# A change to a kernel

A Trainium2 kernel in raw Bass. Each change is traced through the code before it is run; then its result is given, and at the end why.

## The inputs

From the reference program:

~~~python
D_MODEL = 1024
BATCH = 1
SEQ = 256
DEPTH = 2
CTX_LEN = 256
GRID_W = 64
FN_GROUPS = 4
FN_GROUP_DIM = 128
FN_WIDTH = FN_GROUPS * FN_GROUP_DIM
DA_HEADS = 4
DA_HEAD_DIM = 64
DA_V_DIM = 2 * DA_HEAD_DIM
DA_QK_WIDTH = DA_HEADS * 2 * DA_HEAD_DIM
DA_V_WIDTH = DA_HEADS * DA_V_DIM
DA_Q_BLOCK = 128
NA_HEADS = 8
NA_HEAD_DIM = 64
NA_WIDTH = NA_HEADS * NA_HEAD_DIM
NA_ROWS = 8
NA_COLS = 16
NA_Q_BLOCK_W = 16
NA_K_BLOCK_W = 32
ROPE_THETA = 10000.0
ROPE_AXIS_DIM = DA_HEAD_DIM // 2
N_BRANCH = 3
PROJ_SPLITS = (
    FN_WIDTH,
    FN_WIDTH + DA_QK_WIDTH,
    FN_WIDTH + 2 * DA_QK_WIDTH,
    FN_WIDTH + 2 * DA_QK_WIDTH + DA_V_WIDTH,
    FN_WIDTH + 2 * DA_QK_WIDTH + DA_V_WIDTH + NA_WIDTH,
    FN_WIDTH + 2 * DA_QK_WIDTH + DA_V_WIDTH + 2 * NA_WIDTH,
    FN_WIDTH + 2 * DA_QK_WIDTH + DA_V_WIDTH + 3 * NA_WIDTH,
)
PROJ_WIDTH = PROJ_SPLITS[-1] + N_BRANCH * D_MODEL
D_FF = 2816
CONV_W = 3
N_MOD = 6
NORM_EPS = 1e-6
SUBLN_EPS = 1e-5
NEG_INF = -1e30
def setup_inputs(seed=0):
    out = dict(first_inputs(seed))
    for name, value in second_inputs(seed + 1).items():
        if name != "x":
            out[name + "_2"] = value
    return out
def setup_inputs(seed=0):
    import zlib
    import numpy as np
    out = dict(_drawn_inputs(seed))
    spreads = {}
    factors = {'g_mix': 8.0,
     'g_ffn': 5.57,
     'b_gate': 8.0,
     'lam': 3.034,
     'subln_g': 8.0,
     'rpb': 8.0,
     'conv_b': 5.706,
     'ffn1_norm_2': 4.843,
     'mix_norm_2': 3.89,
     'ffn2_norm_2': 6.025,
     'kv_norm_2': 8.0,
     'nsa_k_norm_2': 8.0,
     'cmp_pos_k_2': 8.0,
     'cmp_pos_v_2': 24.592,
     'nsa_q_norm_2': 8.0}
    for name, (base, spread) in spreads.items():
        noise = np.random.default_rng([zlib.crc32(name.encode()), seed]).standard_normal(out[name].shape)
        drawn = base * np.exp(spread * noise) if base else spread * noise
        out[name] = __import__('jax').numpy.asarray(drawn.astype(out[name].dtype))
    for name, factor in factors.items():
        out[name] = (out[name] * factor).astype(out[name].dtype)
    return out
~~~

## The kernel

This version passes the check below. Parts that the changes do not touch are left out, as marked.

~~~python
import itertools
import math
import numpy as np
import concourse.bass as bass
from concourse import mybir
from contextlib import ExitStack
F32 = mybir.dt.float32
F32R = mybir.dt.float32r
ALU = mybir.AluOpType
ACT = mybir.ActivationFunctionType
AX = mybir.AxisListType
NR = 3
# ... lines 13 to 27 left out
NSM = _at
# ... lines 29 to 45 left out
    def up(self, sem, *names):
        self.count[sem] = self.count.get(sem, 0) + 1
        for name in names:
            self.when[name] = (self.sems[sem], self.count[sem])
        return self.sems[sem]
    def landed(self, name, sem, value):
        self.when[name] = (sem, value)
    def at(self, *name):
        return self.when[name] if self.whole else self.when.get(name, (None, 0))
# ... lines 55 to 57 left out
    def wait_ge(self, sem, value):
        if value > self.done.get(id(sem), 0):
            self.done[id(sem)] = value
            self.eng.wait_ge(sem, value)
class Blank:
# ... lines 63 to 65 left out
    tensor_copy = tensor_reduce = reciprocal = memset = dma_start = then_inc = wait_ge = add_instruction = _same
class Slot:
    def __init__(self, i, was):
        self.i, self.was = i, was
class Ring:
    def __init__(self, plan, n, was=()):
        self.plan, self.free, self.i = plan, [list(was) for _ in range(n)], 0
    def take(self):
        while all(f is None for f in self.free):
            assert self.plan.put_off, "ring held"
            self.plan.tick()
        n = len(self.free)
        while self.free[self.i % n] is None:
            self.i += 1
        s = Slot(self.i % n, self.free[self.i % n])
        self.i += 1
        self.free[s.i] = None
        return s
    def give(self, slot, *names):
        self.free[slot.i] = list(names)
class Step:
    def __init__(self, kind, id=(), n=0, b=None, t=None, g=None, p=None, c=0, x=None):
        self.kind, self.id, self.n, self.b, self.t, self.g, self.p, self.c, self.x = kind, id, n, b, t, g, p, c, x
class Gemm:
    def __init__(self, name, kt, T, src, ready, ev, x=None):
        self.name, self.kt, self.T, self.src, self.ready, self.ev, self.x = name, kt, T, src, ready, ev, x
class Slab:
    def __init__(self, j, w, k0, kt, c0, cols, cuts):
        self.j, self.w, self.k0, self.kt, self.c0, self.cols, self.cuts = j, w, k0, kt, c0, cols, cuts
        self.first = None
class Piece:
    def __init__(self, p, slab, cut):
        self.p, self.slab, self.cut, self.kt = p, slab, cut, cut[1] - cut[0]
class Plan:
# ... lines 100 to 105 stand in the diff
        self.pieces = []
        for s in slabs or []:
            s.first = len(self.pieces)
            self.pieces += [Piece(len(self.pieces) + i, s, cut) for i, cut in enumerate(s.cuts)]
        self.every()
    def add(self, kind, *a, **kw):
        self.steps.append(Step(kind, *a, **kw))
# ... lines 113 to 116 left out
    def later(self, ticks, f):
        self.put_off.append(f if ticks == 1 else lambda: self.later(ticks - 1, f))
# ... lines 119 to 122 left out
        while j not in have:
# ... lines 124 to 150 left out
    def run_units(self, units, first):
        for u in units:
            self.tick()
            first(u)
            yield
    def slab(self, w, k0, kt, c0, cols, cuts=()):
        j = len(self.slabs)
        s = self.known[j] if self.known else Slab(j, w, k0, kt, c0, cols, list(cuts))
# ... lines 159 to 180 stand in the diff
            if lead and c == 0:
                yield from self.lead(g, s, (0, 1), hook)
                continue
            for j in range(width // 128):
# ... lines 185 to 191 left out
                self.evac(g, n, b, hook)
                if fine or j == width // 128 - 1:
                    yield
    def lead(self, g, s, ns, hook=None):
        ps, bs = [self.piece(s, j) for j in range(2)], [self.banks.take() for _ in range(2)]
# ... lines 197 to 202 stand in the diff
    def evac(self, g, n, b, hook=None):
        t = None
        if g.ev == "gate":
            t = self.gts.take()
            g.x[2].append(t)
        elif g.ev in ("y", "y0"):
# ... lines 209 to 225 left out
        elif g.ev in ("key", "nsq"):
            self.head_norm_rope((g.name, n), g.ev, b, 256, 128, g.x)
        else:
            self.banks.give(b, ("ev", g.name, n))
# ... lines 230 to 235 stand in the diff
            ps = [self.piece(s, 0), self.piece(s, 1)]
            for i, tt in enumerate(tiles):
# ... lines 238 to 279 left out
        id = (g.name, n)
# ... lines 281 to 283 left out
            def add():
                m1, m2 = self.tmps.take(), self.tmps.take()
                self.add("rope_add", id, n=n, b=b, g=g, t=(m1, m2))
                self.banks.give(b, ("rope_sin",) + id)
                self.tmps.give(m1, ("rope",) + id)
                self.tmps.give(m2, ("rope",) + id)
            self.put_off.append(add)
        self.put_off.append(rotate)
    def subln(self, l, h, T):
        q = self.sqs.take()
        self.add("sub_sq", (l, h), n=T, t=q)
        def sums():
# ... lines 296 to 298 left out
            def scale():
# ... lines 300 to 306 left out
    def head_norm_rope(self, id, kind, ps, T, rows, x):
# ... lines 308 to 314 left out
        def sums():
# ... lines 316 to 318 left out
            def scale():
# ... lines 320 to 331 left out
                    def add():
                        if own:
                            self.add("hn_add", id, n=(T, rows), b=b2, t=(y, own), x=(kind, x))
                            self.banks.give(b2, ("hn_sin",) + id)
                            self.hn.give(y, ("hn_cos",) + id, ("hn_turn",) + id)
                            self.sqs.give(own, ("hn",) + id)
                            return
                        m2 = self.tmps.take()
                        self.add("hn_add", id, n=(T, rows), b=b2, t=(y, m2), x=(kind, x))
                        self.banks.give(b2, ("hn_sin",) + id)
                        self.hn.give(y, ("hn",) + id)
                        self.tmps.give(m2, ("hn",) + id)
# ... lines 344 to 347 left out
    def layer(self, l, nrm):
        T = 512 if l == 0 else 256
# ... lines 350 to 471 left out
        nrm.split(b, T, [("G2", l, 0, (l, 3)), ("G2", l, 1, (l, 3))], T)
        self.mark(f"ffn{l}")
        self.wide = Ring(self, 12)
        self.root_was = [("nmul", b, 7)]
# ... lines 476 to 478 left out
        return nrm
# ... lines 480 to 485 stand in the diff
                store = []
# ... lines 487 to 509 left out
                for j in range(2):
                    self.add("pair", (name, h0 + j), n=base + a0 + j, t=(store[j], store[2 + j]), g=g, x=ci)
                    self.wide.give(store[j], ("pair", name, h0 + j))
                    if store[2 + j] is not store[j]:
# ... lines 514 to 519 stand in the diff
                s = self.slab(w_down, chunks[ci][0], kt, c * 512, 512, [(0, kt, 0, 256), (0, kt, 256, 512)])
                for j in range(4):
# ... lines 522 to 549 left out
        self.root_was = [("root_mul", f"f{i}{l}", 21)]
        yield from self.ffn(f"f{i}{l}", (f"f{i}_in", l), (f"f{i}_out", l), 256, ready, "up_glu", "res_half", (mark, norm), nrm)
    def every(self):
# ... lines 553 to 570 left out
        T = 256
# ... lines 572 to 614 left out
        self.root_was = [("ev", ("sbk", 3), 1), ("ev", ("sbq", 3), 1), ("root_turn", "mix_norm0")]
# ... lines 616 to 683 left out
        was = [f for _ in range(4) for f in self.tmps.take().was]
# ... lines 685 to 738 left out
        self.root_was = [("ns_graw",)] + [("hn_root", ("nsq", 3), i) for i in range(2)]
        nrm = EarlyNorm(self, "ffn2_norm1", "ffn2_norm1")
        self.finish(self.gemm(("nsa_out",), ("nsa_out", 0), 0, 1024, T, ("B", 0), lambda k: ("nso", k // 2), "res_add", hook=nrm, lead=True), False)
        self.finish(self.swiglu(2, 1, "ffn2_norm1", None, "f21"))
        self.add("store")
# ... lines 744 to 751 stand in the diff
    def sum(self):
        if self.square is None:
            return
        plan, (q, k) = self.plan, self.square
        self.square = None
        if self.b is None:
            self.b = plan.banks.take()
# ... lines 759 to 765 stand in the diff
    def split(self, name, T, segs, W, a0=0):
# ... lines 767 to 772 stand in the diff
            m = plan.tmps.take()
            plan.add("nmul", (name, self.name), n=k, t=m, x=(segs[:max(1, W // 256)], W, a0))
            def f(k=k, m=m):
                plan.add("nlow", (name,), n=k, t=m, x=(W, a0))
                plan.tmps.give(m, ("xlo", name, k))
            low.append(f)
            if k > 1:
                low[k - 2]()
            if k == 5:
                plan.ahead(3)
        low[6]()
        low[7]()
        plan.ahead()
        plan.rs_was = [("nmul", name, 7)]
# ... lines 787 to 817 stand in the diff
        self.m, self.dram, self.ev = m, dram, events
        self.FF = m["F"][:, :, :].rearrange("p a b -> p (a b)")
        self.YY = m["Y"][:, :, :].rearrange("p a b -> p (a b)")
        FF, YY = self.FF, self.YY
# ... lines 822 to 841 left out
    def bank(self, s):
        return self.m["banks"][s.i]
    def tmp(self, s):
        return self.m["TMP"][:, s.i, :]
    def sq(self, s):
        return self.m["SQ"][:, s.i, :]
# ... lines 848 to 854 left out
        at = 4096 + (2 * g + i // 2) * 256 + qt * 128
        return self.FF[i % 2 * 64:i % 2 * 64 + 64, at:at + 128]
    def nq2(self, g, j, qt):
        at = 4096 + (2 * g + j) * 256 + qt * 128
# ... lines 859 to 870 left out
        at = 36 * (u % 2) + 12 * what
# ... lines 872 to 876 left out
    def bias(self, qt):
# ... lines 878 to 888 left out
        where, at = src
# ... lines 890 to 898 left out
    def gain(self, seg, k):
# ... lines 900 to 902 left out
    def head(self, kind, x, id, rows):
# ... lines 904 to 906 left out
        gain = self.sm("k_norm", x, 1) if kind == "key" else self.m["LM"][:, 2:3]
        return gain, self.cx(O2, "cos2"), self.cx(O2, "sin2"), self.cx(O2, "rot2"), self.cc("bones")
def sync_program(sp, on, c, plan):
    up, at = c.ev.up, c.ev.at
    for s in plan.slabs:
        if s.j >= NR:
            old = plan.slabs[s.j - NR]
            on.wait_ge(*(at("lo", old.first + len(old.cuts) - 1) if old.cuts else at("used_raw", old.j)))
# ... lines 915 to 919 left out
    sp.dma_start(c.dram["out"], c.m["H"][:, :, 0:256]).then_inc(c.m["outsem"], 16)
    on.wait_ge(c.m["outsem"], 16)
def pool_program(pool, on, c, plan):
    up, at = c.ev.up, c.ev.at
    side = [0]
    AH, AL, BI, CX, H, dram = c.m["AH"], c.m["AL"], c.m["BI"], c.m["CX"], c.m["H"], c.dram
# ... lines 926 to 930 left out
    for s in plan.steps:
        if s.kind == "load":
            name = s.id[0]
            if name in ("consts2", "consts3"):
                on.wait_ge(*at("mark", "pe", "first"))
                on.wait_ge(*at("mark", "dve", "first"))
# ... lines 937 to 954 left out
        elif s.kind == "sqadd":
# ... lines 956 to 960 left out
            pool.tensor_tensor(acc, acc, c.sq(s.t)[:, 0:s.x], ALU.add).then_inc(up("sums", ("sqadd", name, i)), 1)
        elif s.kind == "root_mul":
            x = c.glu(s.t)
            on.wait_ge(*at("rs", s.x))
            on.wait_ge(*at("glu_silu", *s.id))
            pool.tensor_tensor(x, x, c.m["RS"][:, 0:256], ALU.mult).then_inc(up("rooted", ("root_mul",) + s.id), 1)
        elif s.kind == "hn_turn" and s.x[0] == "nsq":
# ... lines 968 to 971 left out
            pool.tensor_tensor(c.sq(s.p)[:, 0:256], c.hn(s.t), cos, ALU.mult).then_inc(up("pooled", ("hn_cos",) + s.id), 1)
# ... lines 973 to 994 left out
def tensor_program(pe, on, c, plan):
    up, at = c.ev.up, c.ev.at
    ident, ones = c.cc("ident"), c.cc("ones")
    F, FF, BI, TMP, RS = c.m["F"], c.FF, c.m["BI"], c.m["TMP"], c.m["RS"]
    SC = c.m["SC"]
    for s in plan.steps:
        kind, id = s.kind, s.id
# ... lines 1002 to 1066 left out
        elif kind == "ada_turn":
# ... lines 1068 to 1072 left out
            for j in range(4):
                t = pe.matmul(c.bank(s.b)[:, 2 * j:2 * j + 2], c.sq(s.t)[:, j * 128:j * 128 + 128], c.m["ST"][:, 28:30], start=True, stop=True)
            t.then_inc(up("acc", ("ada_turn",) + id), 1)
        elif kind == "sqsum":
            i, k = s.n
            if i == 0:
                for f in s.b.was:
# ... lines 1080 to 1086 stand in the diff
                on.wait_ge(*at(*f))
            on.wait_ge(*at("sqadd", id[0], 6))
            pe.matmul(c.bank(s.b)[:, 0:s.x], ones, c.gt(s.t[0])[:, 0:s.x], start=True, stop=False)
            on.wait_ge(*at("xsq", id[0], 7))
            pe.matmul(c.bank(s.b)[:, 0:s.x], ones, c.sq(s.t[1])[:, 0:s.x], start=False, stop=True).then_inc(
                up("acc", ("xsum", id[0])), 1)
        elif kind == "root_turn":
            for f in s.b.was:
                on.wait_ge(*at(*f))
            on.wait_ge(*at("rs", id[0]))
# ... lines 1097 to 1099 left out
        elif kind == "lam":
# ... lines 1101 to 1105 left out
            pe.matmul(c.bank(s.b)[:, 0:2], ones[0:64, :], c.m["ST"][0:64, at_:at_ + 2], start=True, stop=True).then_inc(
# ... lines 1107 to 1176 left out
        elif kind == "sub_sum":
# ... lines 1178 to 1180 left out
            pe.matmul(c.bank(s.b)[:, 0:s.n], ones, c.sq(s.t)[:, 0:s.n], start=True, stop=True).then_inc(
# ... lines 1182 to 1263 left out
        elif kind == "hn_sum":
# ... lines 1265 to 1268 left out
            pe.matmul(c.bank(s.b)[0:rows, 0:T], c.head(*s.x, id, rows)[4], c.sq(s.t)[0:rows, 0:T], start=True, stop=True).then_inc(
# ... lines 1270 to 1325 left out
        elif kind == "ns_t":
# ... lines 1327 to 1334 left out
            for kb in range(2):
                for odd in range(2):
                    k = (2 * half + kb) * 128
                    to = (2 * kb + odd) * 128
# ... lines 1339 to 1370 left out
def scalar_program(act, on, c, plan, nc):
    up, at = c.ev.up, c.ev.at
    m = c.m
    F, FF, ST, EPS, H, AH, BH, Y, RS, LM = m["F"], c.FF, m["ST"], m["EPS"], m["H"], m["AH"], m["BH"], m["Y"], m["RS"], m["LM"]
    BI = m["BI"]
    for s in plan.steps:
# ... lines 1377 to 1383 stand in the diff
                on.wait_ge(*at("wdone", p.p - NW))
            on.wait_ge(*at("raw", p.slab.j))
# ... lines 1386 to 1392 left out
        elif kind == "ada_rows":
# ... lines 1394 to 1396 left out
            act.activation(c.sq(s.t), c.bank(s.b)[:, :], ACT.Copy).then_inc(up("acted", ("ada_rows",) + id), 1)
        elif kind == "sq":
            T, first, after = s.x
            if first:
                act.add_instruction(mybir.InstLoadActFuncSet(name=nc.get_next_instruction_name(), act_func_set_id=6, ins=[], outs=[]))
                if id[0] == "mix0":
                    on.wait_ge(*at("side", "xT"))
# ... lines 1404 to 1410 stand in the diff
            on.wait_ge(*at(*after))
            on.wait_ge(*at("mark", "pe", "A" + name))
            act.activation(AH[:, k, 0:256], H[:, k, 0:256], ACT.Identity, scale=c.gain((gain,), k)).then_inc(
                up("acted", ("xhi",) + id), 1)
        elif kind == "xsq":
# ... lines 1416 to 1422 stand in the diff
            q, x = c.sq(s.t) if i else c.gt(s.b), H[:, s.n, 0:256]
            if first:
                act.activation(q[:, 256:512], x, ACT.Square, scale=c.gain((first,), s.n))
            act.activation(q[:, 0:256], x, ACT.Square).then_inc(up("acted", ("xsq",) + id), 1)
        elif kind == "xroot":
            name, = id
            was, first = s.x
# ... lines 1430 to 1442 stand in the diff
                on.wait_ge(*at(*f))
            on.wait_ge(*at("eps"))
            r = RS[:, 0:s.n]
            act.activation(r, c.bank(s.b)[:, 0:s.n], ACT.Ln, bias=EPS[:, 0:1], scale=1.0 / 1024).then_inc(
                up("acted", ("sd", id[0])), 1)
            on.wait_ge(*at("sd", id[0]))
            act.activation(r, r, ACT.Exp, scale=-0.5).then_inc(up("acted", ("rs", id[0])), 1)
        elif kind == "nmul":
# ... lines 1451 to 1454 left out
            if len(segs[0]) > 1:
                for i, seg in enumerate(segs):
                    t = act.activation(x[:, i * 256:i * 256 + 256], x[:, i * 256:i * 256 + 256], ACT.Identity,
                                       bias=c.mod(seg[3][0], seg[3][1], k, seg[2]))
                t.then_inc(up("acted", ("shift", name, k)), 1)
                on.wait_ge(*at("shift", name, k))
            act.activation(AH[:, k, a0:a0 + W], x[:, 0:W], ACT.Copy).then_inc(up("acted", ("xhi", name, k)), 1)
        elif kind == "lam":
            on.wait_ge(*at("lam_sum", *id))
            act.activation(ST[:, 22 + 4 * id[0]:24 + 4 * id[0]], c.bank(s.b)[:, 0:2], ACT.Exp).then_inc(up("acted", ("lam_exp",) + id), 1)
        elif kind == "ev":
            g, n, T = s.g, s.n, s.g.T
            b, ev = c.bank(s.b), s.g.ev
            if ev == "gate":
# ... lines 1469 to 1473 left out
                act.activation(c.gt(s.t)[:, 0:T], b[:, 0:T], ACT.Tanh, bias=c.sm(f"b_gate{l}", n0 + n, 1), scale=0.5).then_inc(
# ... lines 1475 to 1481 left out
            elif ev == "rope":
                l, base, i0, scale, n_all = g.x
                on.wait_ge(*at("acc", g.name, n))
                on.wait_ge(*at("mark", "pe", f"dft{l}"))
                act.activation(F[:, base + i0 + n, 0:n_all], b[:, 0:n_all], ACT.Copy, scale=scale).then_inc(
# ... lines 1487 to 1492 left out
            elif ev == "naq":
# ... lines 1494 to 1497 left out
                act.activation(F[:, i0 + n, 0:T], b[:, 0:T], ACT.Copy, scale=0.125).then_inc(up("acted", ("ev", g.name, n)), 1)
            elif ev == "up_conv":
# ... lines 1500 to 1504 left out
                act.activation(c.wide(s.t, g), b[:, 0:T], ACT.Identity, bias=c.sm(f"conv_b{l}", n, 1),
                               scale=c.sm(f"conv_w{l}", 44 + n, 1)).then_inc(up("acted", ("upa", g.name, n)), 1)
# ... lines 1507 to 1509 left out
            elif ev == "sbv":
# ... lines 1511 to 1514 left out
                act.activation(FF[:, 4096 + tt * 1024 + c0:4096 + tt * 1024 + c0 + 256], b[:, 0:256], ACT.Identity,
                               scale=LM[:, 16 + tt:17 + tt]).then_inc(
# ... lines 1517 to 1539 left out
        elif kind == "pT":
# ... lines 1541 to 1543 left out
            act.activation(c.sq(s.t)[:, 0:s.n * 128], c.bank(s.b)[:, 0:s.n * 128], ACT.Copy).then_inc(up("acted", ("pT",) + id), 1)
# ... lines 1545 to 1548 left out
        elif kind == "sub_sq":
# ... lines 1550 to 1553 left out
            act.activation(c.sq(s.t)[:, 0:s.n], c.q(h)[:, 0:s.n], ACT.Square).then_inc(up("acted", ("sub_sq",) + id), 1)
        elif kind == "sub_scale":
# ... lines 1556 to 1560 left out
            act.activation(r, c.bank(s.b)[:, 0:s.n], ACT.Ln, bias=EPS[:, 1:2], scale=1.0 / 128).then_inc(up("acted", ("sub_sd",) + id), 1)
            on.wait_ge(*at("sub_sd", *id))
            act.activation(r, r, ACT.Exp, scale=-0.5).then_inc(up("acted", ("sub_rs",) + id), 1)
            on.wait_ge(*at("sub_mul", *id))
            act.activation(BH[:, 4 + h, 0:s.n], c.tmp(s.t)[:, 0:s.n], ACT.Copy).then_inc(up("acted", ("db_hi",) + id), 1)
# ... lines 1566 to 1578 left out
        elif kind == "yh":
# ... lines 1580 to 1582 left out
            act.activation(BH[:, k, 0:s.n], Y[:, k, 0:s.n], ACT.Copy, scale=0.5).then_inc(up("acted", ("yh_hi",) + id), 1)
# ... lines 1584 to 1600 left out
        elif kind == "sb1":
# ... lines 1602 to 1609 left out
            for odd, h in enumerate(heads):
                on.wait_ge(*at("sb_abs", h))
                act.activation(e[odd], e[odd], ACT.Exp, scale=-1.0).then_inc(up("acted", ("sb_exp", h)), 1)
            for odd, h in enumerate(heads):
                on.wait_ge(*at("sb_exp", h))
                act.activation(e[odd], e[odd], ACT.Ln, bias=1.0).then_inc(up("acted", ("sb_ln", h)), 1)
        elif kind == "sb2":
# ... lines 1617 to 1619 left out
            act.activation(ls, ls, ACT.Exp).then_inc(up("acted", ("sb_wexp", h)), 1)
# ... lines 1621 to 1629 left out
        elif kind == "hn_sq":
# ... lines 1631 to 1637 left out
            act.activation(c.sq(s.t)[0:rows, 0:T], x[0:rows, 0:T], ACT.Square).then_inc(up("acted", ("hn_sq",) + id), 1)
        elif kind == "hn_scale":
# ... lines 1640 to 1644 left out
            if s.x[0] == "nsq":
                act.activation(r, c.bank(s.b)[:, 0:T], ACT.Ln, bias=EPS[:, 0:1], scale=1.0 / 64).then_inc(up("acted", ("hn_sd",) + id), 1)
                on.wait_ge(*at("hn_sd", *id))
                act.activation(r, r, ACT.Exp, scale=-0.5).then_inc(up("acted", ("hn_rs",) + id), 1)
            else:
                act.activation(r, c.bank(s.b)[0:rows, 0:T], ACT.Sqrt, bias=EPS[0:rows, 0:1], scale=1.0 / 64).then_inc(
                    up("acted", ("hn_sd",) + id), 1)
        elif kind == "ns_gturn":
            on.wait_ge(*at("ns_gturn"))
            on.wait_ge(*at("mark", "pe", "nsa"))
            act.activation(BI[:, 768:864], c.bank(s.b)[:, 0:96], ACT.Exp, scale=-1.0).then_inc(up("acted", ("ns_gate_exp",)), 1)
        elif kind == "ns_cs":
            u, = id
            on.wait_ge(*at("ns_cb", u))
            act.activation(c.prob_c(s.t), c.prob_c(s.t), ACT.Exp).then_inc(up("acted", ("ns_pc", u)), 1)
# ... lines 1660 to 1684 left out
def vector_program(dve, on, c, plan):
    up, at = c.ev.up, c.ev.at
    m = c.m
    F, FF, ST, EPS, H, Y, RS, LM, MOD = m["F"], c.FF, m["ST"], m["EPS"], m["H"], m["Y"], m["RS"], m["LM"], m["MOD"]
    AH, AL, BH, BL, TMP, BI = m["AH"], m["AL"], m["BH"], m["BL"], m["TMP"], m["BI"]
# ... lines 1690 to 1694 left out
        return ap[:, 0:384].rearrange("p (a b) -> p a b", a=3)[:, 0:3:2, :]
    for s in plan.steps:
# ... lines 1697 to 1703 stand in the diff
            dve.tensor_tensor(c.part("WL", p), c.raw(p.slab)[:, k0:k1, c0:c1], c.part("WH", p).bitcast(F32), ALU.subtract).then_inc(
                up("lo", ("lo", p.p)), 1)
        elif kind == "start":
            dve.memset(EPS[:, 0:1], 1e-6)
            dve.memset(EPS[:, 1:2], 1e-5).then_inc(up("vec", ("eps",)), 1)
# ... lines 1709 to 1717 left out
            dve.tensor_reduce(ST[:, 28:30], strips, AX.X, ALU.add).then_inc(up("vec", ("sel",)), 1)
        elif kind == "ada_turn":
            l, n = id
            bias = c.sm(f"b_ada{l}", n, 4)[:, :, None].to_broadcast([128, 4, 2])
# ... lines 1722 to 1725 left out
            dve.tensor_tensor(x, o, bias, ALU.add).then_inc(up("vec", ("ada_add",) + id), 1)
            for first, dst, g in ((8, m["G1"], "g_mix"), (32, m["G2"], "g_ffn")):
                if first <= n < first + 8:
                    on.wait_ge(*at("ada_add", *id))
                    for q in range(2):
                        stt(dst[:, l, n - first:n - first + 4, q], MOD[:, l, n:n + 4, q], 1.0, c.sm(f"{g}{l}", n - first, 4),
                            ALU.add, ALU.mult).then_inc(up("vec", ("ada_gain",) + id), 1)
        elif kind == "xlow":
            name, k = id
# ... lines 1735 to 1757 stand in the diff
        elif kind == "nmul":
            name, k, (segs, W, a0) = id[0], s.n, s.x
            on.wait_ge(*at("rs", id[1]))
            for f in s.t.was:
                on.wait_ge(*at(*f))
            for i, seg in enumerate(segs):
                cols = slice(i * 256, i * 256 + 256)
                t = stt(c.tmp(s.t)[:, cols], H[:, k, cols], c.gain(seg, k), RS[:, cols], ALU.mult, ALU.mult)
            t.then_inc(up("vec", ("nmul", name, k)), 1)
        elif kind == "nlow":
            W, a0 = s.x
            on.wait_ge(*at("xhi", id[0], s.n))
            dve.tensor_tensor(AL[:, s.n, a0:a0 + W], c.tmp(s.t)[:, 0:W], AH[:, s.n, a0:a0 + W].bitcast(F32), ALU.subtract).then_inc(
# ... lines 1771 to 1776 left out
            dve.tensor_tensor(ST[0:64, a:a + 2], lv[:, :, 0], lv[:, :, 1], ALU.mult).then_inc(up("vec", ("lam_pp", l)), 1)
# ... lines 1778 to 1785 left out
            dve.tensor_copy(c.YF[:, tt, g, :], c.bank(s.b)[:, 0:256]).then_inc(up("vec", ("tok",) + id), 1)
# ... lines 1787 to 1800 left out
            dve.tensor_tensor(x, m1, m2, ALU.add).then_inc(up("vec", ("rope",) + id), 1)
# ... lines 1802 to 1814 left out
        elif kind == "da2":
            col, n, p0, p1 = 4 * s.x, s.n, c.tmp(s.t[0]), c.tmp(s.t[1])
            on.wait_ge(*at("prob", *id, 1))
            dve.reciprocal(ST[:, 8 + col:12 + col], ST[:, col:col + 4]).then_inc(up("vec", ("da_rec",) + id), 1)
# ... lines 1819 to 1827 left out
        elif kind == "sub_scale":
# ... lines 1829 to 1832 left out
            stt(c.tmp(s.t)[:, 0:s.n], c.q(h)[:, 0:s.n], LM[:, 1:2], RS[:, 0:s.n], ALU.mult, ALU.mult).then_inc(
                up("vec", ("sub_mul",) + id), 1)
            on.wait_ge(*at("db_hi", *id))
            dve.tensor_tensor(BL[:, 4 + h, 0:s.n], c.tmp(s.t)[:, 0:s.n], BH[:, 4 + h, 0:s.n].bitcast(F32), ALU.subtract).then_inc(
                up("vec", ("db",) + id), 1)
        elif kind == "na1":
# ... lines 1839 to 1841 left out
            for odd in range(2):
                b, col = c.bank(s.b[odd]), 4 * (at_ % 2) + 2 * odd
                on.wait_ge(*at("score", "na", *id, odd))
                if qt < 2:
                    on.wait_ge(*at("side", "bias", l, i, qt))
                    dve.tensor_tensor(b[:, 0:256], b[:, 0:256], c.bias(qt)[:, odd, :], ALU.add).then_inc(
# ... lines 1848 to 1853 left out
        elif kind == "na2":
            col = 4 * (s.x % 2)
            on.wait_ge(*at("prob", "na", *id, 1))
            dve.reciprocal(ST[:, 8 + col:12 + col], ST[:, col:col + 4]).then_inc(up("vec", ("na_rec",) + id), 1)
# ... lines 1858 to 1872 left out
        elif kind == "ev":
# ... lines 1874 to 1885 left out
                    dve.tensor_tensor(y, y, gt, ALU.add).then_inc(up("vec", ("y", g.name, n)), 1)
# ... lines 1887 to 1891 left out
                dve.tensor_copy(F[:, 4 + i0 + n, :], b[:, :]).then_inc(up("vec", ("ev", g.name, n)), 1)
# ... lines 1893 to 1911 left out
            elif ev == "up_glu" and n < 22:
# ... lines 1913 to 1915 left out
                on.wait_ge(*at("rs", g.x[4]))
                for f in s.t.was:
                    on.wait_ge(*at(*f))
                dve.tensor_tensor(c.glu(s.t), b[:, 0:256], RS[:, 0:256], ALU.mult).then_inc(up("vec", ("ev", g.name, n)), 1)
# ... lines 1920 to 1923 left out
                dve.tensor_tensor(x, x, b[:, 0:256], ALU.mult).then_inc(up("vec", ("ev", g.name, n)), 1)
# ... lines 1925 to 1933 left out
                dve.tensor_tensor(x, b[:, 0:256], x, ALU.add).then_inc(up("vec", ("ev", g.name, n)), 1)
            elif ev in ("sbq", "sbk"):
# ... lines 1936 to 1938 left out
                on.wait_ge(*at("rs", "mix_norm0"))
                stt(FF[:, at_:at_ + 256], b[:, 0:256], 1.0 if ev == "sbk" else 0.125, RS[:, 0:256], ALU.mult, ALU.mult).then_inc(
# ... lines 1941 to 1945 left out
                dve.tensor_copy(c.X2[g.x][64:128, 2 * n + 1, 0:255], b[64:128, 1:256]).then_inc(up("vec", ("ev", g.name, n)), 1)
# ... lines 1947 to 1953 left out
                dve.tensor_tensor(x, x, c.wide(s.t[1], g), ALU.mult).then_inc(up("vec", ("pair_mul",) + id), 1)
            on.wait_ge(*at("pair_hi", *id))
            dve.tensor_tensor(BL[:, s.n, 0:T], x, BH[:, s.n, 0:T].bitcast(F32), ALU.subtract).then_inc(up("vec", ("pair",) + id), 1)
        elif kind == "final":
            on.wait_ge(*at("rs1", "ffn1_norm0"))
# ... lines 1959 to 1972 left out
                dve.tensor_tensor(L, ls, z, ALU.subtract).then_inc(up("vec", ("sb_L", h)), 1)
# ... lines 1974 to 1977 left out
                dve.tensor_tensor(ends(L), ends(L), past2, ALU.mult).then_inc(up("vec", ("sb_past", h)), 1)
# ... lines 1979 to 1982 left out
            dve.tensor_tensor(ls, c.bank(s.b)[:, 0:384], ls, ALU.add).then_inc(up("vec", ("sb_sum", h)), 1)
            on.wait_ge(*at("sb_wexp", h))
            dve.tensor_tensor(ends(ls), ends(ls), past2, ALU.mult).then_inc(up("vec", ("sb_w", h)), 1)
# ... lines 1986 to 2004 left out
            dve.tensor_copy(FF[0:15, 3192:3448], c.bank(s.b)[0:15, 0:256]).then_inc(up("vec", ("vcmp",)), 1)
# ... lines 2006 to 2010 left out
            dve.tensor_tensor(c.hn(s.t), c.bank(s.b)[:, 0:256], RS[:, 0:256], ALU.mult).then_inc(up("vec", ("hn_root",) + id), 1)
# ... lines 2012 to 2029 left out
            dve.tensor_tensor(c.sq(s.t[1])[:, 256:512], c.bank(s.b)[:, 0:256], sin, ALU.mult).then_inc(up("vec", ("hn_sin",) + id), 1)
# ... lines 2031 to 2039 left out
            dve.tensor_tensor(a, a, cos, ALU.mult).then_inc(up("vec", ("hn_sin",) + id), 1)
# ... lines 2041 to 2068 left out
            dve.tensor_scalar(BI[:, 768:864], BI[:, 768:864], 1.0, None, ALU.add).then_inc(up("vec", ("ns_gate_sum1",)), 1)
# ... lines 2070 to 2080 left out
            dve.tensor_tensor(s3, s3, mask, ALU.add).then_inc(up("vec", ("ns_cm", u)), 1)
            on.wait_ge(*at("ns_cm", u))
            dve.tensor_reduce(top, s3, AX.X, ALU.max, negate=True).then_inc(up("vec", ("ns_cx", u)), 1)
# ... lines 2084 to 2103 left out
                dve.tensor_reduce(total[:, 0:12:3], pc, AX.X, ALU.add).then_inc(up("vec", ("ns_ct", u)), 1)
# ... lines 2105 to 2112 left out
            dve.tensor_tensor(w3, w3, gate, ALU.mult).then_inc(up("vec", ("ns_w", u, j)), 1)
            on.wait_ge(*at("ns_w", u, j))
            x = c.prob(s.t[0], 0)[:, nk:2 * nk]
            dve.tensor_scalar(x, x, w[:, 2:3], None, ALU.mult).then_inc(up("vec", ("ns_sc_win0", u, j)), 1)
# ... lines 2117 to 2131 left out
            dve.tensor_copy(c.turned_c(), c.bank(s.b)[0:15, :]).then_inc(up("vec", ("ns_pcT", u)), 1)
# ... lines 2133 to 2144 left out
def build(nc, dram):
    ctx = ExitStack()
    with ctx:
# ... lines 2148 to 2151 left out
        mem = dict(H=sb("H", [128, 8, 512]), AH=sb("AH", [128, 8, 512], F32R), AL=sb("AL", [128, 8, 512], F32R),
                   BH=sb("BH", [128, 8, 512], F32R), BL=sb("BL", [128, 8, 512], F32R), Y=sb("Y", [128, 8, 512]),
                   F=sb("F", [128, 12, 512]), TMP=sb("TMP", [128, 4, 512]), SQ=sb("SQ", [128, 2, 512]), GT=sb("GT", [128, 2, 512]),
                   RS=sb("RS", [128, 512]), BI=sb("BI", [128, 1024]), PV=sb("PV", [128, NSM]),
# ... lines 2156 to 2160 left out
        mem["banks"] = [ctx.enter_context(nc.psum_tensor(f"PS{i}", [128, 512], F32)) for i in range(8)]
# ... lines 2162 to 2165 left out
        plan = Plan(Plan(None).slabs)
# ... lines 2167 to 2274 left out
def kernel(**inputs):
# ... lines 2276 to 2281 left out
    for name, v in host.items():
        arrays[f"in_{name}"] = v
        dram[name] = nc.dram_tensor(f"in_{name}", v.shape, F32, kind="ExternalInput").ap()
    dram["out"] = nc.dram_tensor("out_0", (128, 8, 256), F32, kind="ExternalOutput").ap()
# ... lines 2286 to 2289 left out
~~~

## The check

Each version is built for the chip and then run in the instruction-level simulator with its race detector on. The run must end, and the outputs must be finite and agree with the reference within bounds. A version can fail by a data race, a semaphore race, a deadlock, NaN or inf, wrong values, a read of memory that it has not written, or a refusal by the build. The simulator fills memory that was never written with NaN and refuses most reads of bytes that still belong to an earlier tile.

## Change 1, to the kernel above

~~~diff
--- before.py
+++ after.py
@@ -100,6 +100,7 @@
     def __init__(self, slabs):
         self.known, self.slabs, self.steps, self.put_off = slabs, [], [], []
         self.banks = Ring(self, 8)
+        self.rounded, self.lag = [], False
         self.tmps, self.sqs, self.gts = Ring(self, 4), Ring(self, 2), Ring(self, 2)
         self.rs_was, self.hn_was = [], []
         self.held, self.next_piece, self.used_raw = [False] * NW, 0, set()
@@ -159,22 +160,34 @@
         self.slabs.append(s)
         return s
     def ahead(self, most=NW):
+        self.low_parts()
         while sum(self.held) < most and self.next_piece < len(self.pieces) and not self.held[self.next_piece % NW]:
             p = self.pieces[self.next_piece]
             if any(not s.cuts and s.j not in self.used_raw for s in self.known[:max(0, p.slab.j - NR + 1)]):
                 break
             self.held[p.p % NW] = True
-            self.add("split", p=p)
+            self.add("split_hi", p=p)
+            self.rounded.append(p)
             self.next_piece += 1
+        if not self.lag:
+            self.low_parts()
+    def low_parts(self):
+        for p in self.rounded:
+            self.add("split_lo", p=p)
+        self.rounded = []
     def piece(self, s, i):
         if not self.known:
             return Piece(0, s, s.cuts[i])
         self.ahead()
-        return self.pieces[s.first + i]
+        p = self.pieces[s.first + i]
+        if p in self.rounded:
+            self.low_parts()
+        return p
     def done(self, p):
         self.held[p.p % NW] = False
     def gemm(self, name, w, col0, ncols, T, src, ready, ev, kt=8, k0=0, width=256, fine=True, x=None, hook=None, lead=False):
         g = Gemm(name, kt, T, src, ready, ev, x)
+        self.lag = hook is not None
         for c in range(0, ncols, width):
             per = PIECE // (kt * 128)
             s = self.slab(w, k0, kt, col0 + c, width, [(0, kt, i * 128, (i + per) * 128) for i in range(0, width // 128, per)])
@@ -197,6 +210,8 @@
         self.add("mm_lead", n=ns, b=bs, g=g, p=ps)
         for j in range(2):
             self.done(ps[j])
+        self.ahead()
+        for j in range(2):
             self.tick()
             self.evac(g, ns[j], bs[j], hook)
             yield
@@ -230,6 +245,7 @@
         if hook:
             hook.add(n, ("ev", g.name, n))
     def gemm_tok(self, name, w, col0, ncols, tiles, src, ready, ev, fine=True, x=None):
+        self.lag = False
         g = Gemm(name, 8, 256, src, ready, ev, x)
         for c in range(0, ncols, 256):
             s = self.slab(w, 0, 8, col0 + c, 256, [(0, 4, 0, 256), (4, 8, 0, 256)])
@@ -480,6 +496,7 @@
     def ffn(self, name, w_up, w_down, T, ready, up, res, rx, hook):
         chunks = [[0, 1]] + [list(range(c, c + 4)) for c in range(2, 22, 4)]
         def do_up(ci):
+            self.lag = False
             base = (ci % 2) * 4
             for a0 in range(0, len(chunks[ci]), 2):
                 h0 = chunks[ci][a0]
@@ -514,6 +531,7 @@
                         self.wide.give(store[2 + j], ("pair_mul", name, h0 + j))
                 yield
         def do_down(ci, hook=None):
+            self.lag = hook is not None
             kt = len(chunks[ci])
             g = Gemm((name, "down", ci), kt, T, ("B", (ci % 2) * 4), lambda k: ("pair", name, chunks[ci][0] + k), res, rx)
             for c in range(2):
@@ -744,8 +762,9 @@
 class NormPlan:
     def __init__(self, plan, name, T):
         self.plan, self.name, self.T, self.b, self.n, self.square = plan, name, T, None, 0, None
+        self.ring = plan.tmps if name == "mix0" else plan.sqs
     def add(self, k, after):
-        q = self.plan.sqs.take()
+        q = self.ring.take()
         self.plan.add("sq", (self.name,), n=k, t=q, x=(self.T, self.n == 0 and self.square is None, after))
         self.sum()
         self.square = (q, k)
@@ -759,7 +778,7 @@
         i = self.n
         self.n += 1
         plan.add("sqsum", (self.name,), n=(i, k), b=self.b, t=q, x=self.T)
-        plan.sqs.give(q, ("sqsum", self.name, i))
+        self.ring.give(q, ("sqsum", self.name, i))
         if i == 7:
             plan.add("rstd", (self.name,), b=self.b, n=self.T, x=plan.rs_was)
             plan.banks.give(self.b, ("sd", self.name))
@@ -767,6 +786,7 @@
         plan = self.plan
         self.sum()
         plan.mark("A" + name)
+        plan.lag = False
         plan.ahead(2)
         low = []
         for k in range(8):
@@ -787,31 +807,40 @@
 class EarlyNorm:
     def __init__(self, plan, name, gain, first=None):
         self.plan, self.name, self.gain, self.first, self.n, self.low = plan, name, gain, first, 0, None
+        self.squares = []
     def add(self, k, after):
         plan, i = self.plan, self.n
         self.n += 1
         if i == 0:
             plan.mark("A" + self.name)
             self.acc = plan.gts.take()
+        plan.add("xhi", (self.name, k), x=(after, self.gain))
+        if self.low is not None:
+            plan.add("xlow", (self.name, self.low), x=self.gain)
+        self.low = k
+        self.squares.append((i, k, after))
+        if i > 3:
+            self.square()
+        if i == 7:
+            plan.add("xlow", (self.name, k), x=self.gain)
+            while self.squares:
+                q = self.square()
+            plan.later(1, lambda was=plan.root_was: self.sum(q, was))
+    def square(self):
+        plan, (i, k, after) = self.plan, self.squares.pop(0)
         q = plan.sqs.take() if i else None
-        plan.add("xhi", (self.name, k), x=(after, self.gain))
         plan.add("xsq", (self.name, i), n=k, b=self.acc, t=q, x=(after, self.first))
         if 0 < i < 7:
             plan.add("sqadd", (self.name, i), b=self.acc, t=q, x=512 if self.first else 256)
             plan.sqs.give(q, ("sqadd", self.name, i))
-        if self.low is not None:
-            plan.add("xlow", (self.name, self.low), x=self.gain)
-        self.low = k
-        if i == 7:
-            plan.add("xlow", (self.name, k), x=self.gain)
-            b = plan.banks.take()
-            plan.add("xroot", (self.name,), b=b, x=(plan.root_was, self.first))
-            plan.later(1, lambda: self.sum(b, q))
-    def sum(self, b, q):
+        return q
+    def sum(self, q, was):
         plan, name = self.plan, self.name
+        b = plan.banks.take()
         plan.add("xsum", (name,), b=b, t=(self.acc, q), x=512 if self.first else 256)
         plan.sqs.give(q, ("xsum", name))
         plan.gts.give(self.acc, ("xsum", name))
+        plan.add("xroot", (name,), b=b, x=(was, self.first))
         plan.banks.give(b, ("xroot", name))
 class Mem:
     def __init__(self, m, dram, events):
@@ -1080,7 +1109,7 @@
                     on.wait_ge(*at(*f))
             on.wait_ge(*at("side", "consts"))
             on.wait_ge(*at("sq", id[0], k))
-            pe.matmul(c.bank(s.b)[:, 0:s.x], ones, c.sq(s.t)[:, 0:s.x], start=i == 0, stop=i == 7).then_inc(
+            pe.matmul(c.bank(s.b)[:, 0:s.x], ones, (c.tmp if id[0] == "mix0" else c.sq)(s.t)[:, 0:s.x], start=i == 0, stop=i == 7).then_inc(
                 up("acc", ("sqsum", id[0], i)), 1)
         elif kind == "xsum":
             for f in s.b.was:
@@ -1377,7 +1406,7 @@
         kind, id = s.kind, s.id
         if kind == "mark":
             c.ev.when[("mark", "act", id)] = (m["sem"]["acted"], c.ev.count.get("acted", 0))
-        elif kind == "split":
+        elif kind == "split_hi":
             p = s.p
             k0, k1, c0, c1 = p.cut
             if p.p >= NW:
@@ -1404,7 +1433,8 @@
             on.wait_ge(*at(*after))
             for f in s.t.was:
                 on.wait_ge(*at(*f))
-            act.activation(c.sq(s.t)[:, 0:T], H[:, s.n, 0:T], ACT.Square).then_inc(up("acted", ("sq", id[0], s.n)), 1)
+            act.activation((c.tmp if id[0] == "mix0" else c.sq)(s.t)[:, 0:T], H[:, s.n, 0:T], ACT.Square).then_inc(
+                up("acted", ("sq", id[0], s.n)), 1)
         elif kind == "xhi":
             name, k = id
             after, gain = s.x
@@ -1416,7 +1446,7 @@
             name, i = id
             after, first = s.x
             if i == 0:
-                act.activation(EPS[:, 2:3], EPS[:, 0:1], ACT.Sqrt)
+                act.add_instruction(mybir.InstLoadActFuncSet(name=nc.get_next_instruction_name(), act_func_set_id=6, ins=[], outs=[]))
             on.wait_ge(*at(*after))
             for f in (s.t if i else s.b).was:
                 on.wait_ge(*at(*f))
@@ -1430,13 +1460,18 @@
             on.wait_ge(*at("xsum", name))
             for f in was:
                 on.wait_ge(*at(*f))
-            to = RS[:, 256:512] if first else RS[:, 0:256]
-            act.activation(to, c.bank(s.b)[:, 0:256], ACT.Sqrt, bias=EPS[:, 0:1], scale=1.0 / 1024).then_inc(
+            r, r1 = RS[:, 0:256], RS[:, 256:512]
+            to = r1 if first else r
+            act.activation(to, c.bank(s.b)[:, 0:256], ACT.Ln, bias=EPS[:, 0:1], scale=1.0 / 1024).then_inc(
                 up("acted", ("xsd", name)), 1)
+            on.wait_ge(*at("xsd", name))
+            act.activation(to, to, ACT.Exp, scale=-0.5).then_inc(
+                up("acted", *([("rs1", name)] if first else [("rs", name), ("xroot", name)])), 1)
             if first:
                 on.wait_ge(*at("xmean", name))
-                act.activation(RS[:, 0:256], RS[:, 0:256], ACT.Sqrt, bias=EPS[:, 0:1], scale=1.0 / 1024).then_inc(
-                    up("acted", ("xsd2", name)), 1)
+                act.activation(r, r, ACT.Ln, bias=EPS[:, 0:1], scale=1.0 / 1024).then_inc(up("acted", ("xsd2", name)), 1)
+                on.wait_ge(*at("xsd2", name))
+                act.activation(r, r, ACT.Exp, scale=-0.5).then_inc(up("acted", ("rs2", name)), 1)
         elif kind == "rstd":
             on.wait_ge(*at("sqsum", id[0], 7))
             for f in s.x:
@@ -1697,7 +1732,7 @@
         kind, id = s.kind, s.id
         if kind == "mark":
             c.ev.when[("mark", "dve", id)] = (m["sem"]["vec"], c.ev.count.get("vec", 0))
-        elif kind == "split":
+        elif kind == "split_lo":
             p = s.p
             k0, k1, c0, c1 = p.cut
             on.wait_ge(*at("hi", p.p))
@@ -1735,23 +1770,15 @@
             on.wait_ge(*at("xhi", *id))
             stt(AL[:, k, 0:256], H[:, k, 0:256], c.gain((s.x,), k), AH[:, k, 0:256].bitcast(F32), ALU.mult, ALU.subtract).then_inc(
                 up("vec", ("xlo",) + id), 1)
-        elif kind == "xroot":
+        elif kind == "xroot" and s.x[1]:
             name, = id
-            first = s.x[1]
             r, r1 = RS[:, 0:256], RS[:, 256:512]
-            on.wait_ge(*at("xsd", name))
-            if not first:
-                dve.reciprocal(r, r).then_inc(up("vec", ("rs", name), ("xroot", name)), 1)
-            else:
-                dve.reciprocal(r1, r1).then_inc(up("vec", ("rs1", name)), 1)
-                on.wait_ge(*at("rs1", name))
-                dve.tensor_tensor(r, c.bank(s.b)[:, 256:512], r1, ALU.mult).then_inc(up("vec", ("xroot", name)), 1)
-                on.wait_ge(*at("xroot", name))
-                dve.tensor_tensor(r, r, r1, ALU.mult).then_inc(up("vec", ("xmean", name)), 1)
-                on.wait_ge(*at("xsd2", name))
-                dve.reciprocal(r, r).then_inc(up("vec", ("rs2", name)), 1)
-                on.wait_ge(*at("rs2", name))
-                dve.tensor_tensor(r, r, r1, ALU.mult).then_inc(up("vec", ("rs", name)), 1)
+            on.wait_ge(*at("rs1", name))
+            dve.tensor_tensor(r, c.bank(s.b)[:, 256:512], r1, ALU.mult).then_inc(up("vec", ("xroot", name)), 1)
+            on.wait_ge(*at("xroot", name))
+            dve.tensor_tensor(r, r, r1, ALU.mult).then_inc(up("vec", ("xmean", name)), 1)
+            on.wait_ge(*at("rs2", name))
+            dve.tensor_tensor(r, r, r1, ALU.mult).then_inc(up("vec", ("rs", name)), 1)
         elif kind == "root_turn":
             on.wait_ge(*at("root_turn", *id))
             dve.tensor_copy(LM[:, 16:18], c.bank(s.b)[:, 0:256:128]).then_inc(up("vec", ("root_tok",) + id), 1)
~~~

### Trace

1. Hunks in order.
- Plan: new `rounded`, `lag`.
- `ahead`, `low_parts`, `piece`: step "split" becomes "split_hi" (ACT, WH) and "split_lo" (DVE, WL). `gemm` sets `lag`.
- `lead`: an added `self.ahead()` after both `done` calls.
- `gemm_tok`, `do_up`, `do_down`, `split`: set `lag`.
- NormPlan: squares of "mix0" move from the SQ ring (2 slots) to the TMP ring (4). `sqsum` and `sq` pick `c.tmp` accordingly.
- EarlyNorm: squares trail by four; the bank is taken in `sum`; `xroot` follows `xsum`.
- ACT `xsq`: a table load replaces a dummy Sqrt. ACT `xroot`: Ln then Exp(-0.5). DVE `xroot`: only when `first`, reciprocals gone.

2. Can a matmul meet a piece whose low part is never emitted, or emitted too late? `ahead` begins with `self.low_parts()`, emits high parts, and flushes at once if `lag` is false. With `lag` true, a piece sits in `rounded` until the next `ahead`, or until `if p in self.rounded: self.low_parts()` in `piece`. `piece` runs before the matmul step is added, so split_lo always precedes its consumer in step order. The last piece is requested too, so nothing stays behind.

In the first pass (`known` None) `pieces` is empty and the new `ahead()` in `lead` stops at `0 < 0`. The names "hi" and "lo" are kept: split_lo waits `at("hi", p.p)` and increments "lo". split_hi still waits `wdone` of piece p-NW, and split_lo is behind "hi", so WH and WL are not overwritten early.

3. Can delayed low parts lock the raw ring? Sync reloads raw slab j after "lo" of the last piece of slab j-3. A cycle needs ACT stopped at a split_hi of slab j while the low part of slab j-3 is still in `rounded`. Older entries were flushed at the head of the same `ahead`, so both pieces must be emitted by one lagged call. With two pieces a slab, as the printed cuts of `do_down` give, that is six pieces apart; a lagged call in steady state frees one or two slots. NW stands in left-out lines, but the uncut-slab test `break` is retained. This does not close absolutely; nothing printed makes such a burst under `lag`.

4. The earlier `ahead` in `lead`. `mm_lead` is added first, then both pieces are released, then split_hi into their slots goes on ACT. ACT then waits on `wdone` of mm_lead before the put-off steps that the following `tick` emits. Could mm_lead need an ACT step that is still put off? Its operands come through `g.ready`; for nsa_out that is `("nso", k // 2)`. If "nso" were produced by a put-off ACT step, ACT and PE would wait on each other. The code that adds the nso steps is left out. Put-off steps such as `sums` and `rotate` carry PE work, which would already sit behind mm_lead on PE. For gemms fed by a norm, all xhi and xlow steps are added before the gemm starts. This is the most exposed ordering, with no printed line that shows a cycle.

5. NormPlan "mix0" on TMP. `add(k)` takes a slot, then `sum()` gives the previous: at most two of four are held. Slots run 0,1,2,3,0,...; at k=4 slot 0 carries `("sqsum","mix0",0)`, and the ACT `sq` loops over `s.t.was`. The final `sum()` in `split` occurs before the nmul takes, whose DVE code also waits on `s.t.was`. Writer and reader choose by the same test, `id[0] == "mix0"`, and steps carry `(self.name,)`. TMP is a [128,4,512] buffer indexed `c.tmp(s.t)[:, 0:T]` with T at most 512. An SBUF fp32 moving operand is as legal as SQ was. Eight takes leave both rings' positions unchanged modulo 4 and 2. Whether a left-out DMA touches TMP this early is not visible.

6. EarlyNorm squares. i=0..3 only queue; i=4 emits square 0, i=5 emits 1, i=6 emits 2, i=7 emits 3 and then the loop emits 4,5,6,7. Square 0 uses `t=None` and the acc slot, waiting on `s.b.was`. Squares 1 to 6 take an SQ slot and give it back with the sqadd name. The loop ends with square 7's slot in `q`, which `sum` receives. xsq order on ACT stays 0..7, so a Pool wait on xsq i also covers acc's write by xsq 0 if i≥1, the semaphore being the single in-order "acted" counter. `xsum` waits sqadd 6 and xsq 7.

Does H change before a late square? Each column group n is written by its own `ev` and named in `after`; the `final` step waits for "rs1", which lies behind all squares.

7. Bank and order of the sum. The bank is now taken in the put-off `sum`, just before `xsum`; `xroot` follows, then the give. Could the bank's `was` name an evacuation that itself needs this "rs"? In `lead` the tick comes before the evacuation of either lead bank, so new-gemm events are not yet in the ring. Two lead banks plus one fit in eight. `root_was` is bound at i==7 through the default argument, so a later reassignment does not leak in. Consumers that wait on "rs" behind PE results are also added after xsum.

8. The root arithmetic. Not first: Ln(bank/1024 + eps) into r, increment "xsd", wait on it, Exp(-0.5) in place, one increment named "rs" and "xroot". That equals the old sqrt and reciprocal. `EPS[:, 0:1]` was waited for on ACT at the earlier "rstd". First: ACT produces r1 with "rs1"; DVE waits "rs1", writes r from bank columns 256:512, then r·r1, "xmean". ACT waits "xmean", Ln, "xsd2", Exp, "rs2"; DVE waits "rs2" and multiplies by r1, "rs". Every removed reciprocal has its wait replaced. ACT's bank read ends before DVE's begins by "rs1", so no bank collision. The WAR on r is covered: ACT waits `was` before "rs1".

9. Readers of "rs" such as `root_mul`, `up_glu`, `sbq` and `root_turn` wait by name, so a move from the DVE semaphore to the ACT one follows through `at`. A nonfirst xroot step on DVE no longer matches its branch and emits nothing. The dummy Sqrt wrote `EPS[:, 2:3]`; no printed line reads that column. The Trainium skill's ScalarE page says Ln and Exp share a set; set id 6 is the one already loaded ahead of "sq", which leads to the same Ln and Exp in "rstd".

10. Weighing. No certain fault follows from the printed lines. The riskiest new dependency is the split_hi placed before the tick in `lead`; a deadlock there would need an unseen put-off producer on ACT, or on DVE where split_lo is emitted before the tick too. The riskiest new access is mix0's squares in TMP, closed by `for f in s.t.was` at both ACT `sq` and DVE `nmul`. The forecast is a pass, with deadlock as the main remaining danger.

Verdict before the run: it passes the check (chance of passing: 80 in 100).

### Result

The version passed the check. It also gave the right result on a Trainium2 chip.

## Why change 1 passed

A near version read memory that it had not written, or went out of bounds:

~~~text
RuntimeError: Attempt to read data for sbuf tensor TMP (id: 13) accessed memory that's uninitialized
~~~

From that version to this one:

~~~diff
--- before.py
+++ after.py
@@ -211,4 +211,6 @@
         for j in range(2):
             self.done(ps[j])
+        self.ahead()
+        for j in range(2):
             self.tick()
             self.evac(g, ns[j], bs[j], hook)
@@ -761,6 +763,7 @@
     def __init__(self, plan, name, T):
         self.plan, self.name, self.T, self.b, self.n, self.square = plan, name, T, None, 0, None
+        self.ring = plan.tmps if name == "mix0" else plan.sqs
     def add(self, k, after):
-        q = self.plan.sqs.take()
+        q = self.ring.take()
         self.plan.add("sq", (self.name,), n=k, t=q, x=(self.T, self.n == 0 and self.square is None, after))
         self.sum()
@@ -776,5 +779,5 @@
         self.n += 1
         plan.add("sqsum", (self.name,), n=(i, k), b=self.b, t=q, x=self.T)
-        plan.sqs.give(q, ("sqsum", self.name, i))
+        self.ring.give(q, ("sqsum", self.name, i))
         if i == 7:
             plan.add("rstd", (self.name,), b=self.b, n=self.T, x=plan.rs_was)
@@ -1431,5 +1434,6 @@
             for f in s.t.was:
                 on.wait_ge(*at(*f))
-            act.activation(c.sq(s.t)[:, 0:T], H[:, s.n, 0:T], ACT.Square).then_inc(up("acted", ("sq", id[0], s.n)), 1)
+            act.activation((c.tmp if id[0] == "mix0" else c.sq)(s.t)[:, 0:T], H[:, s.n, 0:T], ACT.Square).then_inc(
+                up("acted", ("sq", id[0], s.n)), 1)
         elif kind == "xhi":
             name, k = id
~~~

The change moves the squares of "mix0" from SQ to TMP. That works only if the writer and the reader name the same buffer.

In this version `self.ring = plan.tmps if name == "mix0" else plan.sqs` supplies the slot and takes it back. ACT writes `(c.tmp if id[0] == "mix0" else c.sq)(s.t)[:, 0:T]`. PE's `sqsum` reads by the same test, after `at("sq", id[0], k)`. So the bytes read are those just written.

The near version lacks the ACT line and the ring lines; it also lacks the `self.ahead()` in `lead`, which moves weight splits and writes no TMP. The listed differences do not touch the matmul, so it already reads `c.tmp` for "mix0", while ACT still fills `c.sq(s.t)`. The "sq" wait is met, yet it orders a write to another buffer. The message names TMP as uninitialized, which fits this read; it does not name the instruction, but of the printed reads of TMP only that of the `sqsum` matmul lacks its writer through the lines that differ.

With the ACT line alone, slots from `sqs` would index TMP without its ring's ownership; not run. The rule comes from the check: memory must be written before it is read.

This version also gave the right result on the chip.

The trace in hindsight. Step 5 decided it: "Writer and reader choose by the same test" is what the near version breaks. Step 10 names the same access but credits `s.t.was`, which guards slot reuse; the matching buffer choice is what the near run tests.

Step 3 is false in "that is six pieces apart": with two pieces a slab, the last piece of slab j-3 is 2j-5 and the first of slab j is 2j, five apart.

Steps 3 and 4 rested on left-out lines: NW, and the code that adds the "nso" steps. The run settles their deadlock doubts for this program: it ended, in the simulator and on the chip. Step 5's doubt about a left-out DMA into TMP showed no race in the simulator.

To carry over. When a change moves an intermediate to another buffer, check that the ring that hands out and takes back the slot, the writing instruction and the reading instruction all switch under the same test; a met semaphore does not show that the bytes read were written.
